# A change to a kernel

A Trainium2 kernel in Tile. Each change is traced through the code before it is run; then its result is given, and at the end why.

## The inputs

From the reference program:

~~~python
D_MODEL = 1024
BATCH = 1
SEQ = 256
DEPTH = 2
GRID_W = 64
CTX_LEN = 256
EPS = 1e-6
N_Q_HEADS = 8
N_KV_HEADS = 2
HEAD_DIM = 64
Q_PER_KV = N_Q_HEADS // N_KV_HEADS
ATTN_WIDTH = N_Q_HEADS * HEAD_DIM
KV_WIDTH = N_KV_HEADS * HEAD_DIM
Q_BLOCK = 128
ROPE_THETA = 10000.0
POOL_WINDOWS = (2, 4, 8, 16)
POOL_GROUP = 128
POOL_WIDTH = POOL_GROUP * len(POOL_WINDOWS)
SG_GROUPS = 4
SG_GROUP_WIDTH = 128
SG_CHUNK = 128
SG_WIDTH = SG_GROUPS * SG_GROUP_WIDTH
CONV_WIDTH = 512
CONV_K = 3
EVEN_IN = ATTN_WIDTH + 2 * KV_WIDTH + POOL_WIDTH
ODD_IN = 2 * SG_WIDTH + 3 * CONV_WIDTH
MIX_WIDTH = ATTN_WIDTH + POOL_WIDTH
N_GROUPS = 4
EXPERTS_PER_GROUP = 4
N_EXPERTS = N_GROUPS * EXPERTS_PER_GROUP
TOP_K = 2
D_EXPERT = 256
ROPE_THETA_2 = 500000.0
NEG_INF = -1e30
NORM_EPS = 1e-6
POS_OFFSET_MAX = 512
PARTIAL_ROT = HEAD_DIM // 4
N_BRANCH = 4
BRANCH_W = 4 * HEAD_DIM
D_FF = 4 * D_MODEL
MLA_HEADS = 4
MLA_NOPE = 64
MLA_ROPE = 32
MLA_V = 64
MLA_Q_LORA = 256
MLA_KV_LORA = 128
def setup_inputs(seed=0):
    out = dict(first_inputs(seed))
    for name, value in second_inputs(seed + 1).items():
        if name != "x":
            out[name + "_2"] = value
    return out
def setup_inputs(seed=0):
    import zlib
    import numpy as np
    out = dict(_drawn_inputs(seed))
    spreads = {}
    factors = {'q_gain': 6.211,
     'k_gain': 5.76,
     'sg_gain': 2.795,
     'router_g_b': 8.0,
     'router_e_b': 8.0,
     'norm1_g_2': 2.725,
     'mla_q_norm_g_2': 8.0,
     'mla_kv_norm_g_2': 8.0,
     'fox_f_bias_2': 3.177,
     'final_g_2': 2.725}
    for name, (base, spread) in spreads.items():
        noise = np.random.default_rng([zlib.crc32(name.encode()), seed]).standard_normal(out[name].shape)
        drawn = base * np.exp(spread * noise) if base else spread * noise
        out[name] = __import__('jax').numpy.asarray(drawn.astype(out[name].dtype))
    for name, factor in factors.items():
        out[name] = (out[name] * factor).astype(out[name].dtype)
    return out
~~~

## The kernel

This version passes the check below. Parts that the changes do not touch are left out, as marked.

~~~python
from contextlib import ExitStack
import numpy as np
import concourse.bass as bass
import concourse.tile as tile
from concourse import mybir
from concourse.bass import ds
from concourse._compat import with_exitstack
F32 = mybir.dt.float32
F32R = mybir.dt.float32r
BF16 = mybir.dt.bfloat16
I32 = mybir.dt.int32
AF = mybir.ActivationFunctionType
ALU = mybir.AluOpType
AX = mybir.AxisListType
PSUM = bass.MemoryType.PSUM
D = 1024
S = 256
NK = 8
EPS = 1e-6
NEG = -1.0e30
CAP = 64
TWO_PI = 6.283185307179586
HEADS = (0, 4, 1, 5, 2, 6, 3, 7)
PF = {}
PB = {}
CT = {}
def _lay(table, sizes):
    at = 0
    for name, n in sizes:
        table[name] = (at, n)
        at += n
    return at
NPF = _lay(PF, [("c", 8), ("cc", 8), ("mod_b0", 48), ("mod_b1", 48), ("n1g", 16), ("n2g", 16),
                ("pool_scale", 4), ("sg_gain", 4), ("conv", 12), ("n1g2", 16), ("n2g2", 16),
                ("fing", 8), ("qng", 4), ("kvng", 2)])
NPB = _lay(PB, [("qg", 64), ("kg", 64), ("sg_b", 512), ("rb0", 20), ("rb1", 20),
                ])
# ... lines 38 to 47 stand in the diff
    V, A, G, T = nc.vector, nc.scalar, nc.gpsimd, nc.tensor
    es = ExitStack()
    with es:
        const = es.enter_context(tc.tile_pool(name="const", bufs=1))
        ring = es.enter_context(tc.tile_pool(name="ring", bufs=4))
        stage = es.enter_context(tc.tile_pool(name="stage", bufs=1))
        psum = es.enter_context(tc.tile_pool(name="psum", bufs=1, space=PSUM))
        def acc(name="acc"):
            return psum.tile([128, 512], F32, name=name, tag="acc", bufs=2)
        def ops(name="ops"):
            return psum.tile([128, 512], F32, name=name, tag="O", bufs=1)
        def sps(name="sps"):
            return psum.tile([128, 512], F32, name=name, tag="S", bufs=3)
        def tps(name="tps"):
            return psum.tile([128, 512], F32, name=name, tag="T", bufs=2)
# ... lines 63 to 69 left out
        nc.scalar.dma_start(pf, I["pf"])
        nc.scalar.dma_start(cst, I["cst"])
        def C(name):
            if name in C1T:
                a, n = C1T[name]
                return cst1[:, a:a + n]
            a, n = CT[name]
            return cst[:, a:a + n]
# ... lines 78 to 81 left out
        c1 = b1.enter_context(tc.tile_pool(name="c1", bufs=1))
        ring_b = b1.enter_context(tc.tile_pool(name="ring_b", bufs=7))
        pb = c1.tile([128, NPB], F32, name="pb")
        cst1 = c1.tile([128, NC1], F32, name="cst1")
# ... lines 86 to 88 left out
        ident, ones = C("ident"), C("ones")
# ... lines 90 to 92 left out
        turn = [0]
        rings = [ring, ring_b, ring_b] * 3 + [ring, ring_b]
        def slot_tile():
            turn[0] = (turn[0] + 1) % len(rings)
            return rings[turn[0]].tile([128, 2048], F32, name="w", tag="w")
        loaded = {}
        def chunk(name, j, n=2048, pool=None):
            if (name, j) in loaded:
                return loaded.pop((name, j))
            t = pool.tile([128, 2048], F32, name="w", tag="w") if pool else slot_tile()
            nc.sync.dma_start(t[:, :n], I[name][j])
            return t
        def split(src, hi, lo):
            A.copy(hi, src)
            V.tensor_sub(lo, src, hi.bitcast(F32))
# ... lines 108 to 116 left out
        def chunk2(name, j, n=1024):
            if (name, j, "parts") in loaded:
                return loaded.pop((name, j, "parts"))
            t = chunk(name, j, 2 * n)
# ... lines 121 to 125 left out
        def mm3(out, ws, xs, first, last, skip=False):
            T.matmul(out, ws[0], xs[0], start=first, stop=False, skip_group_check=skip)
            T.matmul(out, ws[0], xs[1], start=False, stop=False, skip_group_check=skip)
            T.matmul(out, ws[1], xs[0], start=False, stop=last, skip_group_check=skip)
        def pair(shape, name, pool, bufs=1):
            return (pool.tile(shape, F32R, name=name + "h", tag=name + "h", bufs=bufs),
                    pool.tile(shape, F32R, name=name + "l", tag=name + "l", bufs=bufs))
        def token_linear(name, j0, a, done, ncol=512, alloc=acc, between=lambda: None, need=None):
# ... lines 134 to 136 left out
            for k in range(NK):
                kk = k % nh
                if need is None:
# ... lines 140 to 142 left out
                else:
                    if kk == 0:
                        parts = loaded.pop((name, j0 + k // nh, "parts"), None)
                        t = None if parts else chunk(name, j0 + k // nh)
# ... lines 147 to 150 left out
                for b in blocks:
                    for n, aa in enumerate(a):
                        at = pick(aa, lambda z: z[:, k, 128 * b:128 * b + 128])
                        ps = pss[b][:, n * ncol:n * ncol + ncol]
                        first = k == 0 and n == 0
                        T.matmul(ps, at[0], ww[0], start=first, stop=False, skip_group_check=True)
# ... lines 157 to 169 left out
        class Norm:
            def __init__(self, small, anchor, nk=NK, router=None, tag=("sq", 3)):
# ... lines 172 to 174 left out
                if anchor is not None:
                    A.activation(self.tb, anchor, AF.Sqrt, bias=epst, scale=0.0)
                if router:
                    gain, shift, layer = router
                    self.turned = [[sps("ut"), sps("ut")], [sps("ut"), ops("ut")]]
                    self.rw = c1.tile([128, NK, 20], F32, name="rw", tag="rw")
                    nc.scalar.dma_start(self.rw, I[f"rw{layer}"])
                    self.ug = c1.tile([128, NK, S], F32, name="ug", tag="ug")
# ... lines 183 to 185 left out
                    self.sl = c1.tile([128, 20], F32, name="sl", tag="sl")
                    V.tensor_tensor(self.sl, self.ps[:, 128:148], B(f"rb{layer}"), op=ALU.add)
# ... lines 188 to 196 left out
            def add2(self, x, k0):
# ... lines 198 to 203 left out
                for k in (k0, k0 + 1):
# ... lines 205 to 207 left out
                    for b in range(2):
                        T.transpose(self.turned[k // 4][b][:, 128 * (k % 4):128 * (k % 4) + 128],
                                    self.ug[:, k, 128 * b:128 * b + 128], ident)
                self.columns(sqs, k0 == NK - 2)
            def finish(self, dim=D, after=None, pool=None):
# ... lines 213 to 218 left out
                if self.router:
                    self.lg = c1.tile([128, 2, 20], F32, name="lg", tag="lg")
# ... lines 221 to 239 left out
        def row_rms(x, small):
# ... lines 241 to 243 left out
            return norm.finish(c1)
# ... lines 245 to 251 left out
        def rms(x, nk, small, tag=("sq", 3), each=lambda k: None):
# ... lines 253 to 267 left out
        def modulate2(x, r, gain, shift, out, small):
            def step(k):
# ... lines 270 to 290 left out
        class Conditions:
            def __init__(self, small, alloc=acc):
                self.small, self.ps, self.blocks, self.alloc = small, None, [], alloc
            def add(self, n, fill=0):
                for _ in range(n):
                    if self.ps is None:
                        self.ps = self.alloc("mps")
                    layer, j = left.pop(0)
                    at = len(self.blocks)
                    assert not self.blocks or self.blocks[-1] == (layer, j - 1)
                    self.blocks.append((layer, j))
                    for h in range(2):
                        w = chunk(f"mod{layer}", 2 * j + h).rearrange("p (k n) -> p k n", k=4)
# ... lines 304 to 309 left out
            def finish(self):
# ... lines 311 to 313 left out
                layer, j = self.blocks[0]
# ... lines 315 to 320 left out
                b = F(f"mod_b{layer}")[:, 4 * j:4 * (j + n)].rearrange("p (i q) -> p i q", q=4)
                V.tensor_tensor(mods[layer][:, 4 * j:4 * (j + n), :].rearrange("p (i q) r -> p i q r", q=4),
                                p2[:, 0:8 * n].rearrange("p (q i r) -> p i q r", q=4, r=2),
                                b.unsqueeze(3).to_broadcast([128, n, 4, 2]), op=ALU.add)
# ... lines 325 to 330 left out
        def mod_gain(layer, part, row, gain, name):
            g = c1.tile([128, NK], F32, name=name)
            V.scalar_tensor_tensor(g, mods[layer][:, 8 * part:8 * part + 8, row], 1.0, gain,
# ... lines 334 to 337 left out
        def moe(layer, norm, rc, work, blocks):
# ... lines 339 to 342 left out
            def t(n, name):
                return small.tile([128, 2, n], F32, name=name, tag=name)
            def red(out, in_, op):
                V.tensor_reduce(out, in_, axis=AX.X, op=op)
# ... lines 347 to 350 left out
            first = C("first")
            FG = first.unsqueeze(1).to_broadcast([128, 2, 4])
            FE = first.unsqueeze(1).unsqueeze(1).to_broadcast([128, 2, 4, 4])
# ... lines 354 to 364 left out
            V.tensor_tensor(e2, le, b4(em), op=ALU.subtract)
            A.activation(e2, e2, AF.Exp)
            V.tensor_tensor(ge, gl, bc(gm, 4), op=ALU.subtract)
            A.activation(ge, ge, AF.Exp)
            V.tensor_tensor(oe, gl, bc(gm, 4), op=ALU.is_equal)
# ... lines 370 to 373 left out
            V.tensor_tensor(og, oe, bc(om, 4), op=ALU.is_equal)
# ... lines 375 to 378 left out
            V.tensor_tensor(ox, pr, b4(m1), op=ALU.is_equal)
            V.tensor_tensor(ox, ox, FE, op=ALU.mult)
            red(omx, ox, ALU.max)
            V.tensor_tensor(o1, ox, b4(omx), op=ALU.is_equal)
            V.tensor_tensor(pn, pr, o1, op=ALU.subtract)
            red(m2, pn, ALU.max)
            V.tensor_tensor(ox, pn, b4(m2), op=ALU.is_equal)
            V.tensor_tensor(ox, ox, FE, op=ALU.mult)
            red(omx, ox, ALU.max)
            V.tensor_tensor(o2, ox, b4(omx), op=ALU.is_equal)
            og4 = b4(og.unsqueeze(3))
            V.tensor_tensor(o1, o1, o2, op=ALU.add)
            selb = small.tile([128, 2, 16], BF16, name="selb", tag="selb")
            sel, cw = t(16, "sel"), t(16, "cw")
# ... lines 393 to 402 left out
            V.tensor_tensor(m1, m1, gp.unsqueeze(2).to_broadcast([128, 2, 4, 1]), op=ALU.mult)
            V.tensor_tensor(pr, pr, b4(m1), op=ALU.mult)
            V.tensor_tensor(cw.rearrange("p b (g j) -> p b g j", g=4), pr,
                            sel.rearrange("p b (g j) -> p b g j", g=4), op=ALU.mult)
            ah, al = ([stage.tile([128, D], F32R, name=n, tag=n, bufs=2) for _ in range(2)] for n in ("whi", "wlo"))
            for q in range(2):
                for b in range(2):
                    cols = slice(512 * q, 512 * q + 512)
                    A.activation(ah[b][:, cols], norm.turned[q][b], AF.Copy, scale=rc[:, b:b + 1])
            rk = t(16, "rk")
            cn = small.tile([128, 16], F32, name="cn", tag="cn")
            V.scalar_tensor_tensor(rk, sel, 1024.0, rp[:, 0:32].rearrange("p (b n) -> p b n", b=2),
                                   op0=ALU.mult, op1=ALU.add)
            V.tensor_scalar(rk, rk, -1024.0, None, op0=ALU.add)
            V.tensor_copy(cn, rp[:, 32:48])
            P(f"cw{layer}", cw)
            def slots(n, ranks, weights):
                shape = [128, n, CAP]
                oh = small.tile([128, 2, n, CAP], F32R, name="oh", tag=f"oh{n}", bufs=2 if n == 4 else 1)
                ow = small.tile([128, 2, n, CAP], F32, name="ow", tag=f"ow{n}", bufs=2 if n == 4 else 1)
                for b in range(2):
                    V.tensor_tensor(oh[:, b], C("slot").unsqueeze(1).to_broadcast(shape),
                                    ranks[:, b].unsqueeze(2).to_broadcast(shape), op=ALU.is_equal)
                    V.tensor_tensor(ow[:, b], oh[:, b].bitcast(F32),
                                    weights[:, b].unsqueeze(2).to_broadcast(shape), op=ALU.mult)
                return oh, ow
            flip = [0]
            def gather(oh, n):
                w = n * CAP
# ... lines 432 to 434 left out
                else:
                    xg = c1.tile([128, NK, w], F32, name="ug", tag="ug")
                per = 512 // w
                for q in range(NK // per):
                    gp_ = (ops if q % 2 else acc)("gps")
                    for i in range(per):
                        k = per * q + i
                        m = 0
                        for b in range(2):
                            for part in (ah, al):
                                T.matmul(gp_[:, w * i:w * i + w], part[b][:, 128 * k:128 * k + 128],
                                         oh[:, b].rearrange("p e s -> p (e s)"),
# ... lines 447 to 456 left out
            def up(x_, s0, gus, between=lambda: None):
                gu = acc("gu")
                for h in range(2):
                    if h:
                        between()
                    w = [gus(h, e) for e in range(2)]
                    for k in range(4):
                        for e in range(2):
                            T.matmul(gu[64 * e:64 * e + 64, :],
                                     x_[:, 4 * h + k, s0 + 64 * e:s0 + 64 * e + 64],
                                     w[e][:, 512 * k:512 * k + 512],
                                     start=(h == 0 and k == 0), stop=(h == 1 and k == 3),
                                     tile_position=(0, 64 * e))
                sg = small.tile([128, 256], F32, name="sg", tag="sg", bufs=2)
                A.activation(sg, gu[:, 0:256], AF.Silu)
                hh = small.tile([128, 256], F32, name="hh", tag="hh", bufs=2)
                V.tensor_tensor(hh, sg, gu[:, 256:512], op=ALU.mult)
                return hh
            def turn(hh, spread, sfx=""):
                tp = tps("htp")
                for q in range(2):
                    T.transpose(tp[:, 128 * q:128 * q + 128], hh[:, 128 * q:128 * q + 128], ident)
                for b in range(2):
                    T.transpose(tp[:, 256 + 128 * b:384 + 128 * b], spread(b), ident)
                ht = small.tile([128, 256], F32, name="ht", tag="ht" + sfx, bufs=1 if sfx else 2)
                V.tensor_copy(ht, tp[:, 0:256])
                back = small.tile([128, S], F32R, name="back", tag="back" + sfx, bufs=1 if sfx else 2)
                cws = small.tile([128, 1], F32, name="cws", tag="cws" + sfx, bufs=1 if sfx else 2)
                V.tensor_scalar(back, tp[:, 256:512], 0.0, None, op0=ALU.is_gt)
                V.tensor_reduce(cws, tp[:, 256:512], axis=AX.X, op=ALU.add)
                return ht, back, cws
            def down(turned, dns, first, last):
                ht, back, cws = turned
                wd = [dns(e) for e in range(2)]
                yg = pair([128, D], "yg", small, bufs=2)
                for q in range(2):
                    yp = (ops if q else acc)("yp")
                    for k in range(2):
                        for e in range(2):
                            T.matmul(yp[64 * e:64 * e + 64, :],
                                     ht[:, 128 * k + 64 * e:128 * k + 64 * e + 64],
                                     wd[e][:, 1024 * k + 512 * q:1024 * k + 512 * q + 512],
                                     start=(k == 0), stop=(k == 1), tile_position=(0, 64 * e))
                    hi, lo = pick(yg, lambda z: z[:, 512 * q:512 * q + 512])
                    A.activation(hi, yp, AF.Copy, scale=cws)
                    V.scalar_tensor_tensor(lo, yp, cws, hi.bitcast(F32), op0=ALU.mult, op1=ALU.subtract)
                for m in range(NK):
                    for n in range(2):
                        T.matmul(ys[m // 2][:, S * (m % 2):S * (m % 2) + S],
                                 yg[n][:, 128 * m:128 * m + 128], back,
                                 start=(first and m % 2 == 0 and n == 0), stop=last and n == 1,
                                 skip_group_check=True)
                return yg[0]
            g2 = const.tile([128, NK], F32, name=f"g2_{layer}")
            def collect(m):
# ... lines 512 to 518 stand in the diff
                    for q_ in range(2):
                        for b in range(2):
                            cols = slice(512 * q_, 512 * q_ + 512)
                            V.scalar_tensor_tensor(al[b][:, cols], norm.turned[q_][b], late[:, b],
                                                   ah[b][:, cols].bitcast(F32), op0=ALU.mult, op1=ALU.subtract)
                quarter[q] = gather(oh, 4), ow
            prepare(0)
            cond.finish()
# ... lines 527 to 588 stand in the diff
                    V.tensor_copy(g2, mods[layer][:, 40:48, 0])
                def turned(step=step):
                    if step:
                        q, h_ = divmod(step - 1, 2)
                        ow = quarter[q][1]
                        hs[step - 1] = turn(hs[step - 1],
                                            lambda b: ow[:, b, 2 * h_:2 * h_ + 2].rearrange("p e s -> p (e s)"))
                if step == 3 and not layer:
# ... lines 597 to 619 stand in the diff
        def rotary():
            ang = c1.tile([128, 2, 28], F32, name="ang")
            posf = c1.tile([128, 2], F32, name="posf")
            posi = c1.tile([128, 2], I32, name="posi")
            nc.sync.dma_start(posi, I["pos"])
            V.tensor_copy(posf, posi)
            V.tensor_tensor(ang, C("inv").rearrange("p (b n) -> p b n", b=2),
                            posf.unsqueeze(2).to_broadcast([128, 2, 28]), op=ALU.mult)
            MAGIC = 12582912.0
            C1 = 6.28125
            C2 = float(np.float32(TWO_PI - C1))
            C2 = float(np.frombuffer(np.uint32(np.frombuffer(np.float32(C2).tobytes(), np.uint32)[0] & 0xFFFFF000).tobytes(), np.float32)[0])
            C3 = float(TWO_PI - C1 - C2)
            HALF_PI = 1.5707963267948966
            for i in range(2):
                n = c1.tile([128, 2, 28], F32, name="nturn", bufs=2)
                r = c1.tile([128, 2, 28], F32, name="nred", bufs=2)
# ... lines 637 to 647 left out
        with tc.tile_pool(name="l0", bufs=1) as wk:
# ... lines 649 to 651 left out
            nc.sync.dma_start(xT, I["xT"])
# ... lines 653 to 659 left out
            step = modulate2(xT, rx, G0, mods[0][:, 0:8, 0], a, wk)
# ... lines 661 to 664 left out
            def head_rms(x, n, tag):
# ... lines 666 to 668 left out
                V.tensor_reduce(ss, sq, axis=AX.X, op=ALU.add)
# ... lines 670 to 674 left out
            turned = wk.tile([128, 4, 2, 64], F32, name="turned", tag="pw")
            def tables(gain, tag):
                cg, sg = turned[:, 2 * tag], turned[:, 2 * tag + 1]
                cs = C("cos2d").rearrange("p (b d) -> p b d", b=2)
                sn = C("sin2d").rearrange("p (b d) -> p b d", b=2)
                G.tensor_tensor(cg, cs, gain.unsqueeze(1).to_broadcast([128, 2, 64]), op=ALU.mult)
                g5 = rs(gain.unsqueeze(1))
# ... lines 682 to 685 left out
            def rope2d(out, x, n, b, ss, table, tag):
# ... lines 687 to 694 left out
                V.tensor_tensor(out, out, ss.unsqueeze(2).to_broadcast([128, n, 64]), op=ALU.mult)
            token_linear("ein_q", 0, (a,), lambda b, ps: A.copy(
                qq[:, b], ps.rearrange("p (h d) -> p h d", d=64)), alloc=sps, need=step)
            ctxT = c1.tile([128, NK, S], F32, name="ctxT", tag="ug")
            nc.sync.dma_start(ctxT, I["ctxT"])
            nc.sync.dma_start(pb, I["pb"])
            nc.sync.dma_start(cst1, I["cst1"])
            G.tensor_copy(strib, C("stri"))
# ... lines 703 to 705 left out
            step = modulate2(ctxT, rctx, G0c, mods[0][:, 0:8, 1], ac, wk)
            for k in range(NK):
                step(k)
# ... lines 709 to 723 left out
            V.tensor_tensor(kc, kc, ssk[:, 0:4].unsqueeze(2).to_broadcast([128, 4, 64]), op=ALU.mult)
            V.tensor_tensor(kc, kc, B("kg").unsqueeze(1).to_broadcast([128, 4, 64]), op=ALU.mult)
# ... lines 726 to 731 left out
            for b in range(4):
                src = kk[:, b] if b < 2 else kr[:, b - 2]
                T.transpose(tp[:, 128 * b:128 * b + 128], src.rearrange("p h d -> p (h d)"), ident)
# ... lines 735 to 745 left out
            band = c1.tile([128, 4, 2, S], F32, name="band", tag="ug")
            nc.sync.dma_start(band, I["band"])
            pw = wk.tile([128, 4, 128], F32, name="pw", tag="pw")
            nc.sync.dma_start(pw, I["pool_w"])
            pd = wk.tile([128, 4, S], F32, name="pd", tag="qq")
            for g in range(4):
# ... lines 752 to 760 left out
                V.scalar_tensor_tensor(mix[1][:, 4 + g], ps[:, :S], psc, mix[0][:, 4 + g].bitcast(F32),
                                       op0=ALU.mult, op1=ALU.subtract)
            for j in range(4):
# ... lines 764 to 766 left out
                for b in range(2):
# ... lines 768 to 771 left out
                    for g in range(2):
                        sp = spg[g]
                        mx = wk.tile([128, 3], F32, name="mx", tag="mx", bufs=4)
                        V.tensor_reduce(mx[:, 0:1], sp, axis=AX.X, op=ALU.max)
# ... lines 776 to 792 left out
            nc.sync.dma_start(cbf, I["cbf"])
# ... lines 794 to 807 left out
            rc = norm.finish(after=AF.Exp, pool=c1)
        P("h1", xT)
        ring_m = b1.enter_context(tc.tile_pool(name="ring_m", bufs=2))
        rings[:] = [ring, ring_b, ring_b, ring_m, ring, ring_b, ring_b, ring, ring_b, ring_m, ring_b, ring, ring_b]
        with tc.tile_pool(name="m0", bufs=1) as wk:
# ... lines 813 to 816 left out
            rx = norm.finish(c1)
# ... lines 818 to 821 left out
        with tc.tile_pool(name="l1", bufs=1) as wk:
            G1 = mod_gain(1, 1, 0, n1[:, 8:16], "G1")
            a = pair([128, NK, S], "a", wk)
            step = modulate2(xT, rx, G1, mods[1][:, 0:8, 0], a, wk)
            vt = wk.tile([128, 2, 4, 128], F32, name="vt", tag="vt")
            token_linear("oin_v", 0, (a,), lambda b, ps: A.copy(vt[:, b], ps.rearrange("p (g c) -> p g c", g=4)),
                         need=step)
# ... lines 829 to 832 left out
            V.tensor_reduce(ss, sq, axis=AX.X, op=ALU.add)
            A.activation(ss, ss, AF.Sqrt, bias=epst, scale=1.0 / 128)
            V.reciprocal(ss, ss)
            V.tensor_tensor(vf, vf, ss.unsqueeze(2).to_broadcast([128, 8, 128]), op=ALU.mult)
# ... lines 837 to 853 left out
            for part in range(4):
                for cj in range(2):
                    ps = feature_linear("oin", 2 * part + cj, a)
                    two = slice(2 * cj, 2 * cj + 2)
# ... lines 858 to 888 left out
        with tc.tile_pool(name="m1", bufs=1) as wk:
# ... lines 890 to 899 left out
def block2(tc, I, O, E):
    nc = tc.nc
    V, A, G, T = nc.vector, nc.scalar, nc.gpsimd, nc.tensor
    const, ring, xT = E["const"], E["ring"], E["xT"]
    acc, sps, tps, ops, P, C, F = (E[n] for n in ("acc", "sps", "tps", "ops", "P", "C", "F"))
# ... lines 905 to 908 left out
    with ExitStack() as es:
        wk = es.enter_context(tc.tile_pool(name="b2", bufs=1))
        cosT, sinT = E["trig"][:, 0], E["trig"][:, 1]
        def gained(gain, tag):
            hi, lo = pair([128, NK, S], tag, wk)
            def step(k):
# ... lines 915 to 933 left out
        for l in range(2):
            a, step = gained(F("n1g2")[:, 8 * l:8 * l + 8], "act")
# ... lines 936 to 973 left out
            def rope(x, nh, a0, half):
                tm_ = at.tile([128, 2, nh, 2 * half], F32, name="rp", tag=f"rp{nh}_{half}")
                shape = [128, 2, nh, half]
# ... lines 977 to 1019 left out
            for b in range(2):
# ... lines 1021 to 1026 left out
                for i in range(3):
                    src = z[:, 768 + 128 * i:896 + 128 * i] if i < 2 else dup4.rearrange("p a d -> p (a d)")
                    T.transpose(tp[:, 128 * i:128 * i + 128], src, ident)
                A.copy(qiT[:, :, 128 * b:128 * b + 128], tp[:, 0:384].rearrange("p (i t) -> p i t", i=3))
                for q in range(2):
                    tp = (sps if q else tps)("qkt")
                    for i in range(4):
                        src = dup[:, i].rearrange("p a d -> p (a d)") if q else z[:, 128 * i:128 * i + 128]
# ... lines 1035 to 1054 left out
            cps = tps("cum")
# ... lines 1056 to 1105 left out
            for b in range(2):
                nk = 128 * (b + 1)
                dst = sc[:, 0:128] if b == 0 else sc[:, 128:384]
# ... lines 1109 to 1128 left out
            def best(b):
                s0, s1 = (0, 128) if b == 0 else (128, 384)
                src = sc[:, s0:s1]
                for r in range(8):
# ... lines 1133 to 1135 left out
                    src = scw[:, s0:s1]
# ... lines 1137 to 1316 left out
            def lift(n, q, w, gt, alloc):
# ... lines 1318 to 1324 left out
                if mixs[q] is None:
# ... lines 1326 to 1328 left out
            for n in (2, 1, 0, 3):
# ... lines 1330 to 1333 left out
                else:
                    gts = [early.pop((n, q), None) or gate_of(n, q) for q in range(4)]
# ... lines 1336 to 1340 left out
            for q in range(4):
# ... lines 1342 to 1344 left out
                V.scalar_tensor_tensor(lo, z, 0.5, hi.bitcast(F32), op0=ALU.mult, op1=ALU.subtract)
            for cj in range(4):
                ps = feature_linear(f"wo{l}", cj, mx2)
                if cj == 3:
                    E["loaded"][f"up{l}", 0, "parts"] = chunk2(f"up{l}", 0)
                V.tensor_tensor(xT[:, 2 * cj:2 * cj + 2].rearrange("p m t -> p (m t)"), ps,
                                xT[:, 2 * cj:2 * cj + 2].rearrange("p m t -> p (m t)"), op=ALU.add)
                if cj == 0:
                    a, step = gained(F("n2g2")[:, 8 * l:8 * l + 8], "oT")
                step(2 * cj)
                step(2 * cj + 1)
# ... lines 1356 to 1360 left out
            dn = [sps("d0"), sps("d1"), sps("d2"), tps("d3")]
            hid = {}
            def up(cj):
                ps = feature_linear(f"up{l}", cj, a)
                hr = ml.tile([128, 2, S], F32, name="hr", tag="hr", bufs=2)
                hf = hr.rearrange("p m t -> p (m t)")
                A.activation(hf, ps, AF.Relu)
                V.tensor_tensor(hf, hf, hf, op=ALU.mult)
                hid[cj] = pair([128, 2, S], "hid", ml, bufs=2)
                split(hr, hid[cj][0], hid[cj][1])
            def down(cj):
                w = chunk2(f"dw{l}", cj)
                hp = hid.pop(cj)
                order = [(k, m) for m in range(NK) for k in range(2)]
                if cj < 15:
                    order.sort()
                for k, m in order:
                        mm3(dn[m // 2][:, S * (m % 2):S * (m % 2) + S], tile_of(w[k], m),
                            pick(hp, lambda z: z[:, k]),
                            cj == 0 and k == 0 and m % 2 == 0, cj == 15 and k == 1, skip=True)
            up(0)
            for cj in range(16):
                if cj < 15:
                    up(cj + 1)
                elif l == 0:
                    E["stages"].pop()
                    E["loaded"]["tm1", 0, "parts"] = chunk2("tm1", 0)
# ... lines 1388 to 1391 left out
                down(cj)
            E["stages"].pop()
            def arrive(k, dn=dn, r2=r2):
                if k % 2 == 0:
# ... lines 1396 to 1398 left out
                    V.tensor_tensor(dr, dn[q].rearrange("p (m t) -> p m t", m=2),
                                    r2.unsqueeze(1).to_broadcast([128, 2, S]), op=ALU.mult)
# ... lines 1401 to 1406 left out
        def turn(k):
            xg = wk.tile([128, S], F32, name="xg", tag="gt", bufs=GT)
            if k < 4:
                A.activation(xg, xT[:, k], AF.Copy, scale=F("fing")[:, k:k + 1])
            else:
                V.tensor_scalar(xg, xT[:, k], F("fing")[:, k:k + 1], None, op0=ALU.mult)
            for b in range(2):
                T.transpose(banks[k // 4][b][:, 128 * (k % 4):128 * (k % 4) + 128], xg[:, 128 * b:128 * b + 128], ident)
        rc = rms(xT, NK, wk, each=turn, tag=("gt", GT))
# ... lines 1416 to 1423 left out
def host_layout(inp):
    f = lambda n: np.ascontiguousarray(np.asarray(inp[n]))
    W = {}
    def stat(w):
        k, n = w.shape
        return w.reshape(k // 128, 128, n // 256, 2, 128).transpose(2, 1, 3, 0, 4).reshape(n // 256, 128, -1)
    def mov(w):
        n = w.shape[1]
        return w.reshape(2, 4, 128, n // 512, 512).transpose(3, 0, 2, 1, 4).reshape(-1, 128, 2048)
    def kcols(w):
        k, n = w.shape
# ... lines 1435 to 1441 left out
    def put(t, table, name, v):
        at, n = table[name]
        t[:, at:at + n] = v
    mod_b = f("mod_b")
    conv = f("conv_w")[0][:, 0]
    for name, v in (("c", fm(f("c"))), ("cc", fm(f("c_ctx"))), ("mod_b0", fm(mod_b[0])),
# ... lines 1448 to 1452 left out
        put(pf, PF, name, v)
    qg, kg = f("q_gain")[0], f("k_gain")[0]
    rg_w, re_w, rg_b, re_b = f("router_g_w"), f("router_e_w"), f("router_g_b"), f("router_e_b")
    for name, v in (("qg", qg), ("kg", kg), ("sg_b", f("sg_b")),
                    ("rb0", np.concatenate([rg_b[0], re_b[0]])), ("rb1", np.concatenate([rg_b[1], re_b[1]]))):
        put(pb, PB, name, bc(v))
# ... lines 1459 to 1463 left out
    for i in range(2):
# ... lines 1465 to 1467 left out
        gu = np.concatenate([g, u], 2).reshape(16, 2, 4, 128, 512)
        W[f"gu{i}"] = gu.transpose(0, 1, 3, 2, 4).reshape(32, 128, 2048)
        W[f"dn{i}"] = d.reshape(16, 2, 128, 1024).transpose(0, 2, 1, 3).reshape(16, 128, 2048)
# ... lines 1471 to 1478 left out
    ow = f("odd_w_in")[0]
    W["oin_v"] = mov(ow[:, 512:1024])
    W["oin"] = stat(np.concatenate([ow[:, 0:512], ow[:, 1024:1536], ow[:, 2048:2560], ow[:, 1536:2048]], 1))
# ... lines 1482 to 1494 left out
    for l in range(2):
# ... lines 1496 to 1502 left out
        cw = f("nsa_cmp_w_2")[l].reshape(2, 16, 128, 64)
        W[f"cmpk{l}"] = cw[0].transpose(1, 0, 2).reshape(128, 1024)
        W[f"cmpv{l}"] = cw[1].transpose(1, 0, 2).reshape(128, 1024)
# ... lines 1506 to 1508 left out
        W[f"up{l}"] = stat(f("w_up_2")[l])
        W[f"dw{l}"] = f("w_down_2")[l].reshape(16, 2, 128, 1024).transpose(0, 2, 1, 3).reshape(16, 128, 2048)
    c = np.zeros((128, NCT), np.float32)
    c1 = np.zeros((128, NC1), np.float32)
    p, q = r(128)[:, None], r(128)[None, :]
    put(c, CT, "ident", p == q)
    put(c, CT, "ones", 1.0)
    t = r(S)[None, :]
    put(c, CT, "tri", np.concatenate([(p <= t), (p + 128 <= t)], 1))
    put(c1, C1T, "stri", p < q)
    put(c, CT, "sel", p % 32 == r(24)[None, :])
# ... lines 1520 to 1523 left out
        row = (tok // 64).astype(np.float32)[:, None] * inv
        col = (tok % 64).astype(np.float32)[:, None] * inv
        row, col = row.astype(np.float64), col.astype(np.float64)
        cs.append(np.concatenate([np.cos(row), np.cos(row), np.cos(col), np.cos(col)], 1))
        sn.append(np.concatenate([-np.sin(row), np.sin(row), -np.sin(col), np.sin(col)], 1))
    put(c1, C1T, "cos2d", np.concatenate(cs, 1))
    put(c1, C1T, "sin2d", np.concatenate(sn, 1))
    band = np.zeros((S, 4, S), np.float32)
    for g, wd in enumerate((2, 4, 8, 16)):
        for tt in range(S):
            lo, hi = max(tt - wd // 2, 0), min(tt + wd - wd // 2, S)
            band[lo:hi, g, tt] = 1.0 / (hi - lo)
            band[tt, g, tt] -= 1.0
    W["band"] = band.reshape(2, 128, 4, S).transpose(1, 2, 0, 3)
    put(c1, C1T, "slot", np.broadcast_to(r(CAP)[None], (128, CAP)))
# ... lines 1539 to 1544 stand in the diff
    cmask[:, :30] = cm
    put(c, CT, "cmask", cmask)
    hs = np.zeros((128, 4, 128), np.float32)
    for h in range(4):
        hs[h:96:32, h] = -1.0
    put(c, CT, "fb", bc(f("fox_f_bias_2")))
    W["cst"], W["cst1"] = c, c1
    W["cbf"] = np.concatenate([p == q, np.where(q > p, NEG, 0.0), np.where(cm, 0.0, NEG), hs.reshape(128, -1)], 1).astype(np.float32)
    return {k: np.ascontiguousarray(v) for k, v in W.items()}
def kernel(**inputs):
    import concourse.bacc as _bacc
    from concourse.bass_utils import run_bass_kernel_spmd as _run
    arrays = host_layout(inputs)
    nc = _bacc.Bacc("TRN2", target_bir_lowering=False, num_devices=1)
    I = {n: nc.dram_tensor(n, a.shape, mybir.dt.from_np(a.dtype), kind="ExternalInput").ap()
         for n, a in arrays.items()}
    O = {"out": nc.dram_tensor("out", (2, 128, D), F32, kind="ExternalOutput").ap()}
    with tile.TileContext(nc) as tc:
        build(tc, I, O)
    r = _run(nc, [arrays], core_ids=[0])
    return np.ascontiguousarray(r.results[0]["out"]).reshape(1, S, D)
~~~

## The check

Each version is built for the chip and then run in the instruction-level simulator with its race detector on. The run must end, and the outputs must be finite and agree with the reference within bounds. A version can fail by a data race, a semaphore race, a deadlock, NaN or inf, wrong values, a read of memory that it has not written, or a refusal by the build. The simulator fills memory that was never written with NaN and refuses most reads of bytes that still belong to an earlier tile. Tile gives a tile its slot at its first write; tiles of one tag take their slots in the order in which the code first writes them, while other ready work may be reordered; a deadlock over slots is found when the kernel is built.

## Change 1, to the kernel above

~~~diff
--- before.py
+++ after.py
@@ -38,10 +38,10 @@
 NCT = _lay(CT, [("ident", 128), ("ones", 128), ("tri", 512), ("inv", 56), ("cmask", 32),
                 ("fb", 8), ("sel", 24)])
 C1T = {}
-NC1 = _lay(C1T, [("stri", 128), ("cos2d", 128), ("sin2d", 128), ("slot", 64), ("first", 4)])
+NC1 = _lay(C1T, [("stri", 128), ("cos2d", 128), ("sin2d", 128), ("slot", 64), ("first", 4), ("o14", 16), ("o15", 16)])
 NCB = 128 + 128 + 30 + 512
 GT = 9
-FILL = (0,0,0,1,1,1,1,1,0)
+FILL = (0, 0, 0, 1, 1, 2, 1, 1, 0)
 PLAN = (3, 2, 1, 1, 1, 2, 4, 2, 1, 1, 1, 1, 0, 0, 0, 0)
 def build(tc, I, O, stop=None, probe=None):
     nc = tc.nc
@@ -512,7 +512,7 @@
                 residual(m, ys[m // 2][:, S * (m % 2):S * (m % 2) + S], g2[:, m:m + 1])
             quarter = {}
             def prepare(q):
-                oh, ow = slots(4, rk[:, :, 4 * q:4 * q + 4], cw[:, :, 4 * q:4 * q + 4])
+                oh, ow = slots(4, (rkp if q else rk)[:, :, 4 * q:4 * q + 4], (cwp if q else cw)[:, :, 4 * q:4 * q + 4])
                 if q == 0:
                     late = t(1, "late")
                     V.scalar_tensor_tensor(late, rk[:, :, 0:1], 0.0, rc.unsqueeze(2), op0=ALU.mult, op1=ALU.add)
@@ -527,62 +527,113 @@
             cnt = small.tile([128, 16], F32, name="cnt", tag="cnt")
             ov = small.tile([128, 16], F32, name="ov", tag="ov")
             ov2 = small.tile([128, 16], F32, name="ov2", tag="ov2")
-            V.tensor_copy(cnt, cn)
-            V.tensor_scalar(ov, cnt, CAP + 0.5, None, op0=ALU.is_gt)
+            V.tensor_scalar(ov, cn, CAP + 0.5, None, op0=ALU.is_gt)
             for n in (2, 3):
-                V.scalar_tensor_tensor(ov, cnt, n * CAP + 0.5, ov, op0=ALU.is_gt, op1=ALU.add)
-            V.tensor_copy(cnt, ov)
-            src, dst = cnt, ov2
+                V.scalar_tensor_tensor(ov, cn, n * CAP + 0.5, ov, op0=ALU.is_gt, op1=ALU.add)
+            src, dst = ov, ov2
             for sh in (1, 2, 4, 8):
                 V.tensor_copy(dst[:, 0:sh], src[:, 0:sh])
                 V.tensor_tensor(dst[:, sh:], src[:, sh:], src[:, 0:16 - sh], op=ALU.add)
-                src, dst = dst, src
+                src, dst = dst, (cnt if src is ov else src)
             cum = src
             prev = dst
             V.tensor_tensor(prev, cum, ov, op=ALU.subtract)
-            i8 = C("slot")[:, 0:8]
-            blk3 = [128, 8, 16]
-            ind = small.tile(blk3, F32, name="ind", tag="ind")
-            in2 = small.tile(blk3, F32, name="in2", tag="in2")
-            bi = i8.unsqueeze(2).to_broadcast(blk3)
-            ej = C("slot")[:, 0:16].unsqueeze(1).to_broadcast(blk3)
-            V.tensor_tensor(ind, cum.unsqueeze(1).to_broadcast(blk3), bi, op=ALU.is_gt)
-            V.tensor_tensor(in2, prev.unsqueeze(1).to_broadcast(blk3), bi, op=ALU.is_gt)
-            V.tensor_tensor(ind, ind, in2, op=ALU.subtract)
-            def picked(name, x):
-                o = small.tile([128, 8], F32, name=name, tag=name)
-                V.tensor_tensor(in2, ind, x, op=ALU.mult)
-                V.tensor_reduce(o, in2, axis=AX.X, op=ALU.add)
+            iota = C("slot")[:, 0:16]
+            ind = small.tile([128, 8, 16], F32, name="ind", tag="ind")
+            in2 = small.tile([128, 12, 16], F32, name="in2", tag="in2")
+            def owners(name, n, at):
+                o = small.tile([128, n], F32, name=name, tag=name)
+                shape = [128, n, 16]
+                bi = at.unsqueeze(2).to_broadcast(shape)
+                V.tensor_tensor(ind[:, 0:n], cum.unsqueeze(1).to_broadcast(shape), bi, op=ALU.is_gt)
+                V.tensor_tensor(in2[:, 0:n], prev.unsqueeze(1).to_broadcast(shape), bi, op=ALU.is_gt)
+                V.tensor_tensor(ind[:, 0:n], ind[:, 0:n], in2[:, 0:n], op=ALU.subtract)
+                V.tensor_tensor(in2[:, 0:n], ind[:, 0:n], iota.unsqueeze(1).to_broadcast(shape), op=ALU.mult)
+                V.tensor_reduce(o, in2[:, 0:n], axis=AX.X, op=ALU.add)
                 return o
-            eid = picked("eid", ej)
-            off = picked("off", prev.unsqueeze(1).to_broadcast(blk3))
-            has = small.tile([128, 8], F32, name="has", tag="has")
-            V.tensor_reduce(has, ind, axis=AX.X, op=ALU.add)
-            V.tensor_tensor(off, off, i8, op=ALU.subtract)
-            V.tensor_scalar(off, off, float(CAP), -CAP - 8192.0, op0=ALU.mult, op1=ALU.add)
-            V.scalar_tensor_tensor(off, has, 8192.0, off, op0=ALU.mult, op1=ALU.add)
-            rks = small.tile([128, 2, 8], F32, name="rks", tag="rks")
-            cws_ = small.tile([128, 2, 8], F32, name="cws_", tag="cws_")
-            for b in range(2):
-                V.tensor_tensor(rks[:, b], picked("pk", rk[:, b].unsqueeze(1).to_broadcast(blk3)), off,
-                                op=ALU.add)
-                V.tensor_copy(cws_[:, b], picked("pk", cw[:, b].unsqueeze(1).to_broadcast(blk3)))
-            ints = small.tile([128, 9], I32, name="ints", tag="ints")
-            V.tensor_copy(ints[:, 0:1], cum[:, 15:16])
-            V.tensor_copy(ints[:, 1:9], eid)
-            def overflow(i):
-                eids = [nc.values_load_multi_w_load_instructions(
-                    ints[0:1, 1 + 2 * i + e:2 + 2 * i + e], engines=(mybir.EngineType.SP,),
-                    min_val=0, max_val=15)[1][0] for e in range(2)]
-                oh, ow = slots(2, rks[:, :, 2 * i:2 * i + 2], cws_[:, :, 2 * i:2 * i + 2])
+            two = owners("two", 2, iota[:, 0:2])
+            ne, ok, hb = t(1, "ne"), t(1, "ok"), t(1, "hb")
+            ne, ok, hb = ne[:, 0], ok[:, 0], hb[:, 0]
+            sw = small.tile([128, 2], F32, name="sw", tag="sw")
+            order = small.tile([128, 16], F32, name="order", tag="order")
+            dd = small.tile([128, 16], F32, name="dd", tag="dd")
+            V.tensor_tensor(ne, two[:, 0:1], two[:, 1:2], op=ALU.not_equal)
+            V.scalar_tensor_tensor(ok, two[:, 0:1], 3.5, ne, op0=ALU.is_gt, op1=ALU.mult)
+            V.scalar_tensor_tensor(hb, cum[:, 15:16], 1.5, ok, op0=ALU.is_gt, op1=ALU.mult)
+            V.scalar_tensor_tensor(sw[:, 0:1], iota[:, 14:15], two[:, 0:1], ok, op0=ALU.subtract, op1=ALU.mult)
+            V.scalar_tensor_tensor(dd, iota, two[:, 0:1], C("o14"), op0=ALU.is_equal, op1=ALU.subtract)
+            V.scalar_tensor_tensor(order, dd, sw[:, 0:1], iota, op0=ALU.mult, op1=ALU.add)
+            V.scalar_tensor_tensor(sw[:, 1:2], order[:, 15:16], two[:, 1:2], hb, op0=ALU.subtract, op1=ALU.mult)
+            V.scalar_tensor_tensor(dd, order, two[:, 1:2], C("o15"), op0=ALU.is_equal, op1=ALU.subtract)
+            V.scalar_tensor_tensor(order, dd, sw[:, 1:2], order, op0=ALU.mult, op1=ALU.add)
+            ints = small.tile([128, 26], I32, name="ints", tag="ints")
+            V.tensor_copy(ints[:, 2:18], order)
+            perm = small.tile([128, 12, 16], F32, name="perm", tag="perm")
+            shape = [128, 12, 16]
+            V.tensor_tensor(perm, order[:, 4:16].unsqueeze(2).to_broadcast(shape),
+                            iota.unsqueeze(1).to_broadcast(shape), op=ALU.is_equal)
+            rkp, cwp = t(16, "rkp"), t(16, "cwp")
+            for dst_, src_ in ((rkp, rk), (cwp, cw)):
+                for b in range(2):
+                    V.tensor_tensor(in2, perm, src_[:, b].unsqueeze(1).to_broadcast(shape), op=ALU.mult)
+                    V.tensor_reduce(dst_[:, b, 4:16], in2, axis=AX.X, op=ALU.add)
+            def more_blocks():
+                at = small.tile([128, 8], F32, name="at", tag="at")
+                rest = small.tile([128, 2], F32, name="rest", tag="rest")
+                off, has, pk = (small.tile([128, 8], F32, name=n, tag=n) for n in ("off", "has", "pk"))
+                V.scalar_tensor_tensor(at, ok.to_broadcast([128, 8]), 2.0, iota[:, 0:8], op0=ALU.mult, op1=ALU.add)
+                V.tensor_copy(ints[:, 18:26], owners("eid", 8, at))
+                V.tensor_copy(rest[:, 0:1], cum[:, 15:16])
+                V.scalar_tensor_tensor(rest[:, 1:2], ok, -2.0, cum[:, 15:16], op0=ALU.mult, op1=ALU.add)
+                V.tensor_scalar(rest[:, 1:2], rest[:, 1:2], 0.0, None, op0=ALU.max)
+                V.tensor_copy(ints[:, 0:2], rest)
+                shape = [128, 8, 16]
+                def picked(o, x):
+                    V.tensor_tensor(in2[:, 0:8], ind, x.unsqueeze(1).to_broadcast(shape), op=ALU.mult)
+                    V.tensor_reduce(o, in2[:, 0:8], axis=AX.X, op=ALU.add)
+                V.tensor_reduce(has, ind, axis=AX.X, op=ALU.add)
+                picked(off, prev)
+                V.tensor_tensor(off, off, at, op=ALU.subtract)
+                V.tensor_scalar(off, off, float(CAP), -CAP - 8192.0, op0=ALU.mult, op1=ALU.add)
+                V.scalar_tensor_tensor(off, has, 8192.0, off, op0=ALU.mult, op1=ALU.add)
+                rks, cws_, res = t(8, "rks"), t(8, "cws_"), t(2, "res")
+                for b in range(2):
+                    picked(pk, rk[:, b])
+                    V.tensor_tensor(rks[:, b], pk, off, op=ALU.add)
+                    picked(cws_[:, b], cw[:, b])
+                roff = small.tile([128, 1], F32, name="roff", tag="roff")
+                V.tensor_scalar(roff, ok, 8192.0, -CAP - 8192.0, op0=ALU.mult, op1=ALU.add)
+                V.tensor_scalar(res, rkp[:, :, 14:16], roff, None, op0=ALU.add)
+                return rks, cws_, res
+            def value(i):
+                return nc.values_load_multi_w_load_instructions(
+                    ints[0:1, i:i + 1], engines=(mybir.EngineType.SP,), min_val=0, max_val=15)[1][0]
+            def dyn(name, idx, pool=None):
+                w = pool.tile([128, 2048], F32, name="w", tag="w") if pool else slot_tile()
+                nc.sync.dma_start(w, I[name][ds(idx, 1)].rearrange("o p n -> (o p) n"))
+                return w
+            def overflow(ranks, weights, gus, dns):
+                oh, ow = slots(2, ranks, weights)
                 xo = gather(oh, 2)
-                def dyn(name, idx):
-                    t = ring_b.tile([128, 2048], F32, name="w", tag="w")
-                    nc.sync.dma_start(t, I[name][idx].rearrange("o p n -> (o p) n"))
-                    return t
-                hh = up(xo, 0, lambda h, e: dyn(f"gu{layer}", ds(eids[e] * 2 + h, 1)))
-                down(turn(hh, lambda b: ow[:, b].rearrange("p e s -> p (e s)"), "o"),
-                     lambda e: dyn(f"dn{layer}", ds(eids[e], 1)), False, False)
+                hh = up(xo, 0, gus)
+                down(turn(hh, lambda b: ow[:, b].rearrange("p e s -> p (e s)"), "o"), dns, False, False)
+            def overflow_any(i):
+                eids = [value(18 + 2 * i + e) for e in range(2)]
+                overflow(rks[:, :, 2 * i:2 * i + 2], cws_[:, :, 2 * i:2 * i + 2],
+                         lambda h, e: dyn(f"gu{layer}", eids[e] * 2 + h, ring_m),
+                         lambda e: dyn(f"dn{layer}", eids[e], ring_m))
+            experts = {}
+            def weights_of(step, h, e):
+                if (step, h, e) not in loaded:
+                    if step < 2:
+                        c = chunk(f"gu{layer}", 4 * step + 2 * e + h) if h < 2 else chunk(f"dn{layer}", 2 * step + e)
+                    else:
+                        if (step, e) not in experts:
+                            experts[step, e] = value(2 + 2 * step + e)
+                        i = experts[step, e]
+                        c = dyn(f"gu{layer}", i * 2 + h, ring_b if step == 7 else None) if h < 2 else dyn(f"dn{layer}", i, ring if step == 7 else None)
+                    loaded[step, h, e] = c
+                return loaded[step, h, e] if step == 7 else loaded.pop((step, h, e))
             hs = {}
             for step in range(9):
                 if step == 1:
@@ -597,23 +648,28 @@
                     rotary()
                 if step < 8:
                     q, h_ = divmod(step, 2)
-                    hs[step] = up(quarter[q][0], 128 * h_, lambda h, e: chunk(f"gu{layer}", 4 * step + 2 * e + h),
-                                  turned)
+                    hs[step] = up(quarter[q][0], 128 * h_, lambda h, e: weights_of(step, h, e), turned)
                     if h_ == 0 and q < 3:
                         prepare(q + 1)
+                    if step == 1:
+                        rks, cws_, res = more_blocks()
                 else:
                     turned()
                     for e in range(2):
-                        loaded[f"dn{layer}", 14 + e] = chunk(f"dn{layer}", 14 + e, 2048, ring)
-                    over = nc.values_load_multi_w_load_instructions(ints[0:1, 0:1], min_val=0, max_val=8)[1][0]
+                        weights_of(7, 2, e)
+                    over, rest = (nc.values_load_multi_w_load_instructions(
+                        ints[0:1, i:i + 1], min_val=0, max_val=8)[1][0] for i in range(2))
                     with tc.If(over > 0):
-                        overflow(0)
-                        with tc.If(over > 2):
-                            for i in range(1, 4):
-                                overflow(i)
+                        overflow(res, cwp[:, :, 14:16], lambda h, e: weights_of(7, h, e), lambda e: weights_of(7, 2, e))
+                        with tc.If(rest > 0):
+                            overflow_any(0)
+                            with tc.If(rest > 2):
+                                for i in range(1, 4):
+                                    overflow_any(i)
                 if step:
-                    yg = down(hs.pop(step - 1), lambda e: chunk(f"dn{layer}", 2 * (step - 1) + e),
-                              step == 1, step == 8)
+                    yg = down(hs.pop(step - 1), lambda e: weights_of(step - 1, 2, e), step == 1, step == 8)
+            for key in [k for k in loaded if k[0] == 7]:
+                del loaded[key]
             norm = None if layer else RowNorm(small, yg[:, 0:1].bitcast(F32))
             return collect, norm
         trig = const.tile([128, 2, 2, 28], F32, name="trig")
@@ -1539,6 +1595,8 @@
     th = np.float32(500000.0)
     fr = lambda n: (th ** (-np.arange(0, n, 2, dtype=np.float32) / np.float32(n))).astype(np.float32)
     put(c, CT, "inv", np.tile(np.concatenate([fr(16), fr(32), fr(8)]), 2)[None])
+    put(c1, C1T, "o14", (r(16) == 14)[None])
+    put(c1, C1T, "o15", (r(16) == 15)[None])
     put(c1, C1T, "first", np.array([4.0, 3.0, 2.0, 1.0])[None])
     cm = np.concatenate([(16 * r(15)[None] + 31 <= p + 128 * b) for b in range(2)], 1)
     cmask = np.zeros((128, 32), np.float32)
~~~

### Trace

1. The diff in order.
 - Constants: `NC1` gains "o14" and "o15" (16 columns each, 128 bytes per partition in `cst1`). `FILL` entry 5 goes from 1 to 2.
 - `prepare`: quarters 1 to 3 use `rkp`/`cwp` instead of `rk`/`cw`.
 - Routing: the prefix sum now ping-pongs over `ov`, `ov2`, `cnt`. New tiles include `two`, `ne`, `ok`, `hb`, `sw`, `order`, `dd`, `perm`, `rkp`, `cwp`, and `ints` grows to 26 columns.
 - Overflow: the first one takes the residents of positions 14 and 15, and later ones load into `ring_m`.
 - Weights: `weights_of` replaces direct `chunk` calls. Steps 2 to 7 load by register index, and step 7 keeps its tiles (gu in `ring_b`, dn in `ring`).
 - Host: `put` of o14 and o15.

2. Prefix sum. Start: `src, dst = ov, ov2`.
 - sh=1 writes ov2 from ov. The right side sees the old `src`, so `(cnt if src is ov else src)` gives dst=cnt.
 - sh=2 writes cnt from ov2, then src=cnt, dst=ov2. sh=4 writes ov2 from cnt. sh=8 writes cnt from ov2.
 - End: cum=cnt, prev=ov2, and `ov` has never been overwritten, so `V.tensor_tensor(prev, cum, ov, op=ALU.subtract)` is the exclusive sum. Each trip writes `0:sh` and `sh:`, so cnt is full without the removed copy.

3. Owners. `cum > b` minus `prev > b` marks the expert with prev<=b<cum; with no such block the row is zero and the owner reads as 0. `ind` has 8 rows and `in2` has 12; n is 2, then 8, so both fit. `ind` is overwritten by the "eid" call, and `picked` wants exactly that later content.

4. Permutation by hand. Is `order` a permutation in every case?
 - two0=6, two1=9, three blocks: ne=1, ok=1, hb=1. sw0=14-6=8, so position 6 becomes 14 and position 14 becomes 6. sw1=15-9=6, so position 9 becomes 15 and position 15 becomes 9.
 - two0=5, two1=14: after the first swap 14 sits at position 5. The second finds it there, writes 15 at 5 and 14 at 15.
 - two0=15, one block: positions 14 and 15 swap. hb=0 because cum[15]=1, so sw1=0.
 - two0=2: ok=0, so sw0 and sw1 are 0 and the order is the identity.
 - Since two1>two0>=4 whenever hb=1, positions 0 to 3 never move. Steps 0 and 1 may keep the fixed chunks of positions 0 to 3. Every value lies in 0..15.

5. Permuted ranks. `perm` is 12 by 16 for `order[:, 4:16]`, and the reduce writes `dst_[:, b, 4:16]`. Are columns 0:4 of `rkp` read unwritten? The readers are `(rkp if q else rk)[:, :, 4 * q:4 * q + 4]` with q>=1, `rkp[:, :, 14:16]` and `cwp[:, :, 14:16]`. None reaches 0:4. A one-hot sum of integers is exact in fp32.

6. Coverage of overflow blocks.
 - ok=1: roff=8192-64-8192=-64, so ranks 64..127 of positions 14 and 15 become 0..63. `ne` makes the first owner a one-block expert. If the second owner has more blocks, `at = iota + 2` carries them: off=(prev-at)*64-64, and for prev=1, at=2 that is -128, its third capacity slice.
 - hb=0: position 15's expert has at most 64 tokens, so its shifted ranks are negative and match no slot.
 - ok=0: roff=-8256 matches nothing, `at` starts at 0, `rest` equals the total. No block is lost or counted twice.
 - 512 assignments give at most 7 overflow blocks, while `overflow_any` covers 8 and `max_val=8` holds.

7. Register indices. `ints[:, 2:18]` holds order; `value(2 + 2 * step + e)` reads column 6 for step 2, e=0 (order[4]) and column 17 for step 7, e=1 (order[15]). `overflow_any` reads 18..25. Columns 0, 1 and 18:26 are written in `more_blocks()` at step 1, before the reads at step 8. `i * 2 + h` is at most 31 of 32 gu rows, and dn at most 15 of 16.

8. Do weights follow slots? Step s uses positions 2s and 2s+1: oh from quarter s//2, gu and dn from `experts[step, e]`. `turned` takes `ow` of the same quarter. They agree.

9. Held tiles. At step 7, `ring_b if step == 7` writes four of 7 slots, held through the step-8 overflow. Can a later write starve? After them come step 6's two dn tiles through `slot_tile`, at most two in `ring_b`, leaving one of seven free. Their reader `down(hs.pop(6))` precedes the If. Step 8 adds two tiles in `ring` (4 slots). Nothing printed before the If needs more.

10. `ring_m` inside the If has two slots. `up` fetches two tiles for h=0, uses them, then two for h=1; `down` fetches two. Each pair's readers precede the next pair's writes, so no cycle. Outside users of `ring_m` that come earlier in code have been read by then. `ring_m` is bound before the layer-0 mixture runs.

11. `loaded` keys. Non-step-7 keys are popped on first use. Step-7 keys stay for both the overflow and `down`, then `del loaded[key]` clears them, so layer 1 cannot receive layer 0 tiles. `k[0] == 7` against string names is simply false.

12. PSUM. The overflow still runs `down(..., False, False)` between steps 6 and 7 of the accumulation, with the first start flag at step 1. The Trainium skill's PSUM page says a matmul without the first flag adds where the bit is set; the extra matmuls keep that form and columns.

13. Operands. The new vector work is fp32 in SBUF with [128,1] scalars starting at partition 0, so the Trainium skill's Vector warning on inputs in different quadrants does not bite. `ints` is written by VectorE conversion of exact small integers. `o14`/`o15` come from `cst1`, loaded in layer 0 before any mixture; the host writes them at the same table offsets.

14. Open places. The use of `FILL` is left out, so the sixth unit cannot be traced. PLAN sums to 20, and four more blocks would make all 24 condition blocks; if `FILL` counted blocks, `left.pop(0)` could run dry, but no printed line says so. SBUF growth is about 2 KiB and the total cannot be formed. Twelve extra index loads per mixture are short-lived registers.

15. Forecast: no fault in the printed lines. The riskiest new access is the step-7 gu tiles read inside the If and held in `ring_b`; the seven slots against four held plus at most two closes it. Residual doubt is the hidden `FILL` use, space and register handling. A pass is expected.

Verdict before the run: it passes the check (chance of passing: 73 in 100).

### Result

The version passed the check.

## Why change 1 passed

A near version deadlocked:

~~~text
DeadlockException: Deadlock detected!
Tile w_2873 (needed by I-2802, BassTileConditionalBlock from kernel.py::664) is waiting for a slot of tag 'w' (without tag= or offset=, a tile's tag is its name) of pool 'ring_m' (bufs=2); only 1 of that tag's slots is held (by w_2593), but this control-flow block can't start until as many are free as its body uses.
If the tiles on a line above must be live at the same time, raise bufs= for their tag or give some of them another tag.
  line 1620, in kernel: with tile.TileContext(nc) as tc:
~~~

From that version to this one:

~~~diff
--- before.py
+++ after.py
@@ -632,5 +632,5 @@
                             experts[step, e] = value(2 + 2 * step + e)
                         i = experts[step, e]
-                        c = dyn(f"gu{layer}", i * 2 + h) if h < 2 else dyn(f"dn{layer}", i)
+                        c = dyn(f"gu{layer}", i * 2 + h, ring_b if step == 7 else None) if h < 2 else dyn(f"dn{layer}", i, ring if step == 7 else None)
                     loaded[step, h, e] = c
                 return loaded[step, h, e] if step == 7 else loaded.pop((step, h, e))
~~~

The easiest place to break was a weight tile held across `with tc.If(over > 0):`. Step-7 weights stay in `loaded`: the overflow reads them inside the block, and `down` reads the dn tiles again after it. They therefore cannot free their slots before the block starts.

The block body also fills `ring_m` (bufs=2), because `overflow_any` calls `dyn(..., ring_m)` two tiles at a time. The message states the rule for the block it names: that block cannot start until as many `ring_m` slots are free as its body uses.

This version keeps the held tiles elsewhere. Step 7's gu tiles go to `ring_b if step == 7` and its dn tiles to `ring if step == 7`, so none of them occupies `ring_m`.

The near version lacked those two arguments and took `slot_tile()`, whose rotation includes `ring_m`. Its message reports one `ring_m` slot held by w_2593 while w_2873 of the conditional block waits. w_2593 is likely a step-7 weight, though the message does not say so. With one of two `ring_m` slots held by w_2593, the block that the message names, line 664's `with tc.If(rest > 0):`, can never begin. That deadlock was found while building.

On a chip. No chip run of this version is shown, and a pass in the simulator leaves that open.

The trace in hindsight. Steps 9 and 10 decided it: step 9 found the four gu tiles held in `ring_b`, and step 10 saw that the body uses both `ring_m` slots. Recounted: 7-4-2 leaves one, 12 index loads, at most 7 overflow blocks, `PLAN` sums to 20.

The trace missed the deciding rule, as the message puts it: the block at line 664, `with tc.If(rest > 0):`, can't start until as many `ring_m` slots are free as its body uses. Step 10 checked pair after pair inside the block and that outside users of `ring_m` have been read by then, without naming that rule, and step 15 credited the seven `ring_b` slots rather than keeping the held tiles out of `ring_m`.

Step 14 rested on left-out lines; the pass settles its doubts about `FILL`, space and register handling for this build and input.

To carry over. When weights loaded before a Tile conditional are kept for reads inside or after it, check which pool each held tile lands in. A tag the body fills can need its slots free before the block starts, so a rotating allocator should not place a held tile in that pool when it has no slot to spare, as `ring_m` (bufs=2) here.
